# A change to a kernel

A Trainium2 kernel in Tile for eight cores. Each change is traced through the code before it is run; then its result is given, and at the end why.

## The inputs

From the reference program:

~~~python
D_MODEL = 1024
BATCH = 1
SEQ = 256
DEPTH = 2
D_MIX = D_MODEL
N_MIXERS = 4
D_GROUP = D_MIX // N_MIXERS
HEADS_PER_MIXER = 4
HEAD_DIM = D_GROUP // HEADS_PER_MIXER
POOL_WINDOWS = (2, 4, 8, 16)
CONV_WIDTH = 3
CHUNK = 128
D_FF = 2816
D_IN = D_GROUP * 7
SPLITS = tuple(D_GROUP * i for i in (1, 2, 3, 4, 5, 6))
ALPHA = (2 * DEPTH) ** 0.25
BETA = (8 * DEPTH) ** -0.25
LN_EPS = 1e-5
kernel_name = "hybrid_headgroup_fourier_pool_conv_gmlp_encoder"
_drawn_inputs = setup_float32
def setup_float32(seed: int = 0) -> dict:
    key = jax.random.key(0)
    ks = jax.random.split(key, 24)
    L = DEPTH
    def nrm(k, shape, scale):
        return jax.random.normal(k, shape, jnp.float32) * scale
    return {
        "x": nrm(ks[0], (BATCH, SEQ, D_MODEL), 1.0),
        "ffn1_w_gate": nrm(ks[1], (L, D_MODEL, D_FF), D_MODEL ** -0.5),
        "ffn1_w_up": nrm(ks[2], (L, D_MODEL, D_FF), D_MODEL ** -0.5),
        "ffn1_w_down": nrm(ks[3], (L, D_FF, D_MODEL), BETA * D_FF ** -0.5),
        "ln1_g": 1.0 + nrm(ks[4], (L, D_MODEL), 0.05),
        "ln1_b": nrm(ks[5], (L, D_MODEL), 0.02),
        "mix_w_in": nrm(ks[6], (L, D_MODEL, D_IN), D_MODEL ** -0.5),
        "pool_w": nrm(ks[7], (L, HEADS_PER_MIXER, HEAD_DIM, HEAD_DIM), HEAD_DIM ** -0.5),
        "pool_scale": 1.0 + nrm(ks[8], (L, D_GROUP), 0.1),
        "conv_w": nrm(ks[9], (L, CONV_WIDTH, D_GROUP), CONV_WIDTH ** -0.5),
        "gmlp_ln_g": 1.0 + nrm(ks[10], (L, D_GROUP), 0.05),
        "gmlp_ln_b": nrm(ks[11], (L, D_GROUP), 0.02),
        "gmlp_w_s": nrm(ks[12], (L, HEADS_PER_MIXER, CHUNK, CHUNK), CHUNK ** -0.5),
        "gmlp_b_s": 1.0 + nrm(ks[13], (L, HEADS_PER_MIXER, CHUNK), 0.02),
        "mix_w_out": nrm(ks[14], (L, D_MIX, D_MODEL), BETA * D_MIX ** -0.5),
        "ln2_g": 1.0 + nrm(ks[15], (L, D_MODEL), 0.05),
        "ln2_b": nrm(ks[16], (L, D_MODEL), 0.02),
        "ffn2_w_gate": nrm(ks[17], (L, D_MODEL, D_FF), D_MODEL ** -0.5),
        "ffn2_w_up": nrm(ks[18], (L, D_MODEL, D_FF), D_MODEL ** -0.5),
        "ffn2_w_down": nrm(ks[19], (L, D_FF, D_MODEL), BETA * D_FF ** -0.5),
        "ln3_g": 1.0 + nrm(ks[20], (L, D_MODEL), 0.05),
        "ln3_b": nrm(ks[21], (L, D_MODEL), 0.02),
    }
def setup_float32(seed=0):
    import zlib
    import numpy as np
    out = dict(_drawn_inputs(seed))
    spreads = {}
    factors = {'pool_scale': 10.966, 'gmlp_ln_g': 17.499, 'gmlp_ln_b': 43.366, 'gmlp_b_s': 22.001}
    for name, (base, spread) in spreads.items():
        noise = np.random.default_rng([zlib.crc32(name.encode()), seed]).standard_normal(out[name].shape)
        drawn = base * np.exp(spread * noise) if base else spread * noise
        out[name] = __import__('jax').numpy.asarray(drawn.astype(out[name].dtype))
    for name, factor in factors.items():
        out[name] = (out[name] * factor).astype(out[name].dtype)
    return out
def setup_inputs():
    return {k: jnp.asarray(v).astype(jnp.bfloat16) for k, v in setup_float32(0).items()}
~~~

## The kernel

This version passes the check below. Parts that the changes do not touch are left out, as marked.

~~~python
import numpy as np
import ml_dtypes
from concourse import mybir
import concourse.bass as bass
BF = mybir.dt.bfloat16
F32 = mybir.dt.float32
AF = mybir.ActivationFunctionType
ALU = mybir.AluOpType
ENG = mybir.EngineType
DEPTH = 2
D = 1024
FF = 352
FT = ((0, 128), (128, 128), (256, 96))
ALPHA = (2 * DEPTH) ** 0.25
EPS = 1e-5
GROUP = [list(range(8))]
NB = 6
YSPLIT = {(0, 1): 64, (1, 0): 64, (3, 1): 64, (4, 0): 64, (5, 1): 64}
ZSPLIT = {(1, 0): 64, (4, 0): 64}
def input_shard_spec():
    ax = ("core_a", "core_b", "hbm")
    return {
        "ffn1_w_gate": (None, None, ax),
        "ffn1_w_up": (None, None, ax),
        "ffn1_w_down": (None, ax, None),
        "ffn2_w_gate": (None, None, ax),
        "ffn2_w_up": (None, None, ax),
        "ffn2_w_down": (None, ax, None),
    }
def _tables():
# ... lines 31 to 48 left out
    for r in range(8):
        for j in range(3):
            for l in range(DEPTH):
                for q in range(2):
                    own[r, (2 * j + q) * 16 + l * 8 + r, 4 * j + 2 * l + q] = 1
    return dft_seq, dft_head, np.stack(bands).astype(bf), own.astype(bf)
def kernel(tc, ins, outs):
    nc = tc.nc
    V, A, G, PE, SP = nc.vector, nc.scalar, nc.gpsimd, nc.tensor, nc.sync
# ... lines 58 to 71 left out
    LNS = ("ln1", "ln2", "ln3")
    with tc.sbuf_pool(name="w", bufs=1) as wp, tc.sbuf_pool(name="xb", bufs=1) as xp, \
            tc.sbuf_pool(name="tmp", bufs=2) as tp, tc.psum_pool(name="ps", bufs=1) as pp:
        def T(shape, dt, name):
            return wp.tile(shape, dt, name=name)
        def psum(shape, dt, tag, bufs, name):
            return pp.tile(shape, dt, tag=tag, bufs=bufs, name=name)
        def gu_bank(shape, name, dt=F32):
            return psum(shape, dt, "gu", 3, name)
        def misc_bank(shape, name, dt=F32):
            return psum(shape, dt, "misc", 3, name)
        state = {"anchor": None}
        def load(dst, src):
            ins_ = SP.dma_start(out=dst, in_=src)
            if state["anchor"] is not None:
                tc.add_manual_dep(
                    ins_.ins, state["anchor"].ins.name,
                    mybir.DependencyInfo(mybir.DependencyClass.Sync, mybir.DependencyReason.DATA), reason="pace")
            return ins_
        identb = T([128, 128], BF, "identb")
        xn = T([128, 2, D], BF, "xn")
        A.dma_start(out=identb[:], in_=identb_d[:, :])
        SP.dma_start(out=xn[:, 0, :], in_=x_in[0, 0:128, :])
        SP.dma_start(out=xn[:, 1, :], in_=x_in[0, 128:256, :])
# ... lines 96 to 99 left out
        wd = [T([128, 3, D], BF, f"wd{i}") for i in range(4)]
        def ffn_loads(i):
            l, nm = i // 2, ("ffn1", "ffn2")[i % 2]
            g = ins[nm + "_w_gate"][l].rearrange("(k p) f -> p k f", p=128)
            u = ins[nm + "_w_up"][l].rearrange("(k p) f -> p k f", p=128)
            dn = ins[nm + "_w_down"][l]
            r = []
            for k in range(0, 8, 2):
                r.append(lambda k=k: load(wg[i][:, k:k + 2, :], g[:, k:k + 2, :]))
                r.append(lambda k=k: load(wu[i][:, k:k + 2, :], u[:, k:k + 2, :]))
            r.append(lambda: load(wd[i][:, 0, :], dn[0:128, :]))
            r.append(lambda: load(wd[i][:, 1, :], dn[128:256, :]))
            r.append(lambda: load(wd[i][0:96, 2, :], dn[256:352, :]))
            return r
        wap = [T([128, 8, 128], BF, f"wap{l}") for l in range(DEPTH)]
        wnf = [T([128, 8 * 352 + 32], BF, f"wn{l}") for l in range(DEPTH)]
        wn = [t[:, 0:8 * 352].rearrange("p (k f) -> p k f", k=8) for t in wnf]
# ... lines 117 to 132 left out
        def mix_loads(l):
            wi = ins["mix_w_in"][l].rearrange("(k p) c -> p k c", p=128)
            wo_d = ins["mix_w_out"][l].rearrange("(m r) d -> m r d", m=4)
            r = []
            r.append(lambda: load(wap[l][:, :, 0:64], wi[:, :, bass.ds(grp * 64, 64)]))
            r.append(lambda: load(wap[l][:, :, 64:128], wi[:, :, bass.ds(grp * 64 + 256, 64)]))
            for q in range(4):
                r.append(lambda q=q: load(wt[l][:, :, 32 * q:32 * q + 32], wi[:, :, bass.ds(pid * 32 + 256 * (q + 2), 32)]))
            for k in range(0, 8, 4):
                r.append(lambda k=k: load(wn[l][:, k:k + 4, 96:352], wi[:, k:k + 4, 1536:1792]))
            for p, m in enumerate((2, 0, 1, 3)):
                r.append(lambda p=p, m=m: load(wo[l][32 * p:32 * p + 32, :],
                                               wo_d[m:m + 1, bass.ds(pid * 32, 32), :].rearrange("o r d -> (o r) d")))
            return r
        warm = T([128, 512], BF, "warm")
        V.memset(warm[:], 0.0)
        ones_b = T([128, 1], BF, "ones_b")
        V.memset(ones_b[:], 1.0 / D)
        e_bs = T([128, 128], BF, "e_bs")
        V.memset(e_bs[:], 0.0)
        V.memset(e_bs[0:1, 96:128], 1.0)
        mhalf = T([128, 1], F32, "mhalf")
        V.memset(mhalf[:], -0.5)
        epsln = T([128, 1], F32, "epsln")
        V.memset(epsln[:], EPS / ALPHA ** 2)
        own_bc = T([96, 2, 128], BF, "own_bc")
        lm = [T([128, 128], BF, f"lm{h}") for h in range(2)]
        for h in range(2):
            V.memset(lm[h][:], 0.0)
            V.memset(lm[h][:, 3:4], 1.0)
        qall = [T([128, 416], BF, f"qall{h}") for h in range(2)]
        vn = [T([128, 128], BF, f"vn{h}") for h in range(2)]
        zc = T([128, 258], BF, "zc")
        gbx = T([128, 6, 2, 8], BF, "gbx")
        selx = T([96, 6, 128], BF, "selx")
        corrx = T([128, 6, 128], BF, "corrx")
        cctm = T([128, 4, 2, 128], BF, "cct")
        cct = [cctm[:, t] for t in range(3)]
        for t in (fold[0], bse):
            G.memset(t[:], 0.0)
        small = []
        for i, nm in enumerate(LNS):
            for j, q in enumerate(("g", "b")):
                small.append((lnr[(2 * i + j) * 16:(2 * i + j) * 16 + 16, :], ins[f"{nm}_{q}"].rearrange("l (k p) -> (l k) p", p=128)))
        small.append((ownsel[:], own_sel[bass.ds(gpid, 1), :, :].rearrange("o r c -> (o r) c")))
        small.append((fold[0][0:64, 0:64], dft_head[bass.ds(gpar, 1), :, :].rearrange("o c j -> (o c) j")))
        small.append((pw[64:128, :, :], ins["pool_w"][:, bass.ds(ggrp, 1), :, bass.ds(gpar * 32, 32)].rearrange("l o c j -> (o c) l j")))
        small.append((psc[64:128, :, :], ins["pool_scale"][None, :, bass.ds(gpid * 32, 32)].to_broadcast([64, DEPTH, 32])))
        for dst, src in small:
            G.dma_start(out=dst, in_=src)
        V.memset(selx[:], 0.0)
        for t in wnf:
            V.memset(t[:, 8 * 352:], 0.0)
        for t in (*wgf, *wuf):
            V.memset(t[:, 8 * FF:8 * FF + 32], 0.0)
        for t in (fold[1], *convd, *qall, *vn, zc, cctm):
            G.memset(t[:], 0.0)
        ml0, ml1 = mix_loads(0), mix_loads(1)
        big = ffn_loads(0) + ml0[:2] + ml0[6:8]
        for i, f in enumerate(big):
            f()
        late = []
        late.append((wsr[:], ins["gmlp_w_s"][:, bass.ds(grp, 1), :, :].rearrange("l o q k -> (o q) l k")))
        late.append((cw[32:64, :, :], ins["conv_w"][:, :, bass.ds(pid * 32, 32)].rearrange("l k c -> c l k")))
        late.append((bse[0:1, :, :], ins["gmlp_b_s"][:, bass.ds(grp, 1), :].rearrange("l o q -> o l q")))
        late.append((gmg[:], ins["gmlp_ln_g"][None, :, bass.ds(pid * 32, 32)].to_broadcast([128, DEPTH, 32])))
        late.append((gmb[:], ins["gmlp_ln_b"][None, :, bass.ds(pid * 32, 32)].to_broadcast([128, DEPTH, 32])))
        queue = ml0[2:6] + [lambda d=d: load(*d) for d in late]
        queue += [lambda: load(dseq[:], dft_seq[:, :].rearrange("(t p) c -> p t c", p=128)),
                 lambda: load(band[:], bands[bass.ds(grp, 1), :, :].rearrange("o (t p) c -> p (o t) c", p=128))]
        queue += ml0[8:] + ffn_loads(1)
        f2 = ffn_loads(2)
        f3 = ffn_loads(3)
        queue += f2 + ml1[:8] + f3[:6] + ml1[8:] + f3[6:]
        def pace(anchor, n):
            state["anchor"] = anchor
            for _ in range(n):
                if queue:
                    queue.pop(0)()
        corrg = [T([128, 2, 384], BF, f"corrg{i}") for i in range(2)]
        corrm = T([128, 512], BF, "corrm")
        lnown = T([128, 12], F32, "lnown")
        def bufs(shape, dt, nm):
            return [[xp.tile(shape, dt, name=f"{nm}{b}{h}") for h in range(2)] for b in range(NB)]
        def two(shape, dt, nm):
            t = [[xp.tile(shape, dt, name=f"{nm}{b}{h}") for h in range(2)] for b in range(2)]
            return [t[b % 2] for b in range(NB)]
        def cut(t, n):
            return [(t[:, 8 * c:8 * c + 8 * n].rearrange("p (r f) -> p r f", r=8), c, n) for c in range(0, 128, n)]
        ysend, yrecv = two([128, 8 * 128], BF, "ys"), bufs([128, 8 * 128], BF, "yr")
        zsend = two([128, 128], BF, "zs")
        zbuf = bufs([128, 8 * 128], BF, "zr")
        ypieces = {(b, h): (cut(ysend[b][h], YSPLIT.get((b, h), 128)), cut(yrecv[b][h], YSPLIT.get((b, h), 128)))
                   for b in range(NB) for h in range(2)}
        zpieces = {(b, h): cut(zbuf[b][h], ZSPLIT.get((b, h), 128)) for b in range(NB) for h in range(2)}
        zrecv = [[zbuf[b][h][:].rearrange("p (r f) -> p r f", r=8) for h in range(2)] for b in range(NB)]
        ssend, srecv = two([128, 2], F32, "ss"), bufs([128, 8, 2], F32, "sr")
        ends = [(0, 0, 128), (1, 0, 128)]
        osend = [xp.tile([n, 128], BF, name=f"os{i}") for i, (h, c, n) in enumerate(ends)]
        orecv = [xp.tile([n, 8, 128], BF, name=f"or{i}") for i, (h, c, n) in enumerate(ends)]
        esend = [xp.tile([n, 2], F32, name=f"es{i}") for i, (h, c, n) in enumerate(ends)]
        erecv = [xp.tile([n, 8, 2], F32, name=f"er{i}") for i, (h, c, n) in enumerate(ends)]
        shared = [t[:] for g_ in (yrecv, zbuf[:NB - 1], srecv[:NB - 1], [orecv, erecv]) for r in g_ for t in r]
        xt0 = xp.tile([128, 8, 256], BF, name="xt0")
        xres = [[xp.tile([128, 128], BF, name=f"xres{p}{h}") for h in range(2)] for p in range(2)]
        rows = [[xp.tile([128, 128], BF, name=f"rows{p}{h}") for h in range(2)] for p in range(2)]
        rbc = [[xp.tile([128, 128], BF, name=f"rbc{p}{h}") for h in range(2)] for p in range(2)]
        rs = [xp.tile([128, 1], F32, name=f"rs{h}") for h in range(2)]
        rsb = [xp.tile([128, 1], BF, name=f"rsb{h}") for h in range(2)]
        epsv = [xp.tile([128, 1], F32, name=f"epsv{h}") for h in range(2)]
        with tc.collective(replica_groups=GROUP, shared_outs=shared, sems=45) as cc, \
                tc.manual_schedule(engines={ENG.PE, ENG.DVE, ENG.Activation, ENG.Pool}):
            sem_i = [0]
            def exchange(dst, src, **kw):
                s = cc.sems[sem_i[0]]
                sem_i[0] += 1
                inc = cc.remote_dma_broadcast_einops(dst, src, remote_sem=s, **kw)
                cc.wait_inc(s, inc, acquire=[dst])
            def all_gather(dst, src):
                exchange(dst, src, repeat="R p f -> S p R f")
            def all_to_all(dst, src):
                exchange(dst, src, rearrange="R p S f -> S p R f")
            def warm_up(n):
                w = misc_bank([128, 512], "wps")
                for i in range(n):
                    PE.matmul(w[:], warm[:, 0:128], warm[:], start=True, stop=True)
            def initial():
                for h in range(2):
                    for kk in range(0, 8, 4):
                        t = misc_bank([128, 4, 128], "tps", BF)
                        for k in range(4):
                            PE.transpose(t[:, k, :], xn[:, h, (kk + k) * 128:(kk + k + 1) * 128], identb[:])
                        if kk:
                            A.activation(xt0[:, kk:kk + 4, 128 * h:128 * h + 128], t[:], AF.Copy)
                        else:
                            V.tensor_copy(xt0[:, kk:kk + 4, 128 * h:128 * h + 128], t[:])
            def prep_own():
                for h in range(2):
                    V.tensor_copy(xres[1][h][:].rearrange("p (o t) -> p o t", o=1), xt0[:, bass.ds(vpid, 1), 128 * h:128 * h + 128])
            def prep_lnown():
                o = misc_bank([128, 12], "ops")
                PE.matmul(o[:], lnr[:], ownsel[:], start=True, stop=True)
                V.tensor_copy(lnown[:], o[:])
            def prep_ln():
                t = gu_bank([128, 96], "tps", BF)
                PE.transpose(t[:], lnr[:], identb[0:96, 0:96])
                tv = t[:].rearrange("p (j q l k) -> p j l q k", j=3, q=2, l=DEPTH)
                for l in range(DEPTH):
                    V.tensor_copy(gbx[:, 3 * l:3 * l + 3, :, :], tv[:, :, l])
                V.tensor_copy(selx[:, 0:5, 2:4], ownsel[:, 0:10].rearrange("p (a q) -> p a q", q=2))
                for q in range(2):
                    V.tensor_copy(own_bc[:, q, :], ownsel[:, 10 + q:11 + q].to_broadcast([96, 128]))
            def prep_corrx():
                for a0, n in ((0, 4), (4, 2)):
                    t = misc_bank([128, 4, 128], "cps")
                    for a in range(n):
                        PE.matmul(t[:, a, :], selx[:, a0 + a, :], lnr[:], start=True, stop=True)
                    A.activation(corrx[:, a0:a0 + n, :], t[:, 0:n, :], AF.Copy)
            def prep_mix_small(l):
                if l:
                    G.tensor_copy(fold[l][0:64, 0:64], fold[0][0:64, 0:64])
                G.tensor_tensor(fold[l][64:128, 64:96], pw[64:128, l, :], psc[64:128, l, :], ALU.mult)
            def prep_mix_conv(l):
                cwf = tp.tile([64, 3], F32, name="cwf")
                if l:
                    G.tensor_copy(cwf[32:64, :], cw[32:64, l, :])
                else:
                    A.activation(cwf[32:64, :], cw[32:64, l, :], AF.Copy)
                for k in range(3):
                    if l:
                        G.tensor_scalar(convd[l][32:64, k, 0:32], identb[32:64, 32:64], cwf[32:64, k:k + 1], None, ALU.mult)
                    else:
                        A.activation(convd[l][32:64, k, 0:32], identb[32:64, 32:64], AF.Copy, scale=cwf[32:64, k:k + 1])
            class Fold:
                def __init__(self, l, bank):
                    self.l, self.bank = l, bank
                def t(self, kk):
                    t = self.bank([128, 4, 128], "tps", dt=BF)
                    for k in range(4):
                        PE.transpose(t[:, k, :], wap[self.l][:, kk + k, :], identb[:])
                    self.w = tp.tile([128, 4, 128], BF, name="wapt")
                    A.activation(self.w[:], t[:], AF.Copy)
                def m(self, kk):
                    f = self.bank([128, 4, 96], "fps")
                    for k in range(4):
                        PE.matmul(f[:, k, :], self.w[:, k, :], fold[self.l][:], start=True, stop=True)
                    if self.l == 0 and kk:
                        V.tensor_copy(wn[self.l][:, kk:kk + 4, 0:96], f[:])
                    else:
                        A.activation(wn[self.l][:, kk:kk + 4, 0:96], f[:], AF.Copy)
            def prep_mix_ws(l):
                t = misc_bank([128, 128], "tps", BF)
                PE.transpose(t[:], wsr[:, l, :], identb[:])
                A.activation(wst[l][:], t[:], AF.Copy)
            def y_bank(shape, name):
                return psum(shape, F32, "y", 2, name)
            def down_send(b, h, lhs, rhs, nk, scale, order, banks, mid=None, pre=None):
                src, dst = ypieces[b, h]
                ys = [[banks[2 * i + q]([128, 4, n], "yps") for q in range(2)] for i, (_, c, n) in enumerate(src)]
                first = None
                for k, i in order:
                    if mid is not None and k == nk - 1:
                        mid()
                        mid = None
                    _, c, n = src[i]
                    for q in range(2):
                        for d in range(4):
                            m = PE.matmul(ys[i][q][:, d, :], lhs(k, 4 * q + d), rhs(k)[:, c:c + n], start=(k == 0 and d == 0), stop=(k == nk - 1 and d == 3))
                            first = first or m
                if pre is not None:
                    pre()
                for i, (v, c, n) in enumerate(src):
                    V.tensor_scalar(v[:, 0:4, :], ys[i][0][:], scale, None, ALU.mult)
                    A.activation(v[:, 4:8, :], ys[i][1][:], AF.Copy, scale=scale)
                    all_to_all(dst[i][0], v)
                return first
            class Red:
                def __init__(self, b, h, j, l, corr_prev, end=None):
                    self.b, self.h, self.j, self.l, self.cp, self.end = b, h, j, l, corr_prev, end
                    self.c, self.n = (0, 128) if end is None else ends[end][1:]
                    self.pairs = {}
                def pair(self):
                    for v, c, n in ypieces[self.b, self.h][1]:
                        t = tp.tile([128, 4, n], BF, name=f"pair{n}")
                        V.tensor_tensor(t[:], v[:, 0:4, :], v[:, 4:8, :], ALU.add)
                        self.pairs[c] = t
                def sums(self, send=True, moments=True):
                    b, h, p = self.b, self.h, (self.b + 1) % 2
                    self.z, first = [], None
                    for _, c0, n0 in (zpieces[b, h] if self.end is None else ypieces[b, h][1]):
                        z = misc_bank([128, n0], "zps")
                        m = PE.matmul(z[:], identb[:], xres[p][h][:, c0:c0 + n0], start=True, stop=False)
                        first = first or m
                        if self.cp is not None:
                            PE.matmul(z[:], corrx[:, self.cp, :], rows[p][h][:, c0:c0 + n0], start=False, stop=False)
                        ys = [(v, c, n) for v, c, n in ypieces[b, h][1] if c0 <= c < c0 + n0]
                        for v, c, n in ys:
                            v, m = (self.pairs[c], 4) if c in self.pairs else (v, 8)
                            for r in range(m):
                                PE.matmul(z[:, c - c0:c - c0 + n], identb[:], v[:, r, :], start=False, stop=(r == m - 1 and c + n == c0 + n0))
                        self.z.append((z, c0, n0))
                        if self.end is None:
                            A.activation(zsend[b][h][:, c0:c0 + n0], z[:], AF.Copy, scale=lnown[:, self.col():self.col() + 1])
                    self.zb = tp.tile([128, 2, 128], BF, name="zb")
                    if send:
                        self.send()
                    if moments:
                        self.moments()
                    return first
                def col(self):
                    return 4 * self.j + 2 * self.l
                def moments(self):
                    for z, c, n in self.z:
                        A.activation(self.zb[:, 0, c:c + n], z[:], AF.Copy)
                        A.activation(self.zb[:, 1, c:c + n], z[:], AF.Square)
                        if self.end is not None:
                            A.activation(zsend[self.b][self.h][:, c:c + n], z[:], AF.Copy, scale=lnown[:, self.col():self.col() + 1])
                def send(self):
                    b, h = self.b, self.h
                    if self.end is None:
                        for v, c, n in zpieces[b, h]:
                            all_gather(v, zsend[b][h][:, c:c + n])
                def stats(self):
                    b, h, c, n = self.b, self.h, self.c, self.n
                    snd, rcv = (ssend[b][h], srecv[b][h]) if self.end is None else (esend[self.end], erecv[self.end])
                    s = misc_bank([n, 2], "sps")
                    for i in range(2):
                        PE.matmul(s[:, i:i + 1], self.zb[:, i, c:c + n], ones_b[:], start=True, stop=True)
                    V.tensor_copy(snd[:], s[:])
                    all_gather(rcv[:], snd[:])
            def chain_steps(b, h):
                st = tp.tile([128, 2], F32, name="st")
                V.tensor_reduce(st[:], srecv[b][h][:].rearrange("p r s -> p s r"), mybir.AxisListType.X, ALU.add)
                yield
                msq = tp.tile([128, 1], F32, name="msq")
                V.scalar_tensor_tensor(msq[:], st[:, 0:1], st[:, 0:1], epsln[:], ALU.mult, ALU.subtract)
                yield
                var = tp.tile([128, 1], F32, name="var")
# ... lines 411 to 419 left out
            def run(*gens):
                gens = list(gens)
                while gens:
                    gens = [g for g in gens if next(g, gens) is not gens]
            def chain(b, h):
                run(chain_steps(b, h))
            def chain_bc(b, h, act=False):
                p = b % 2
                t = misc_bank([128, 128], "bps")
                first = PE.matmul(t[:], lm[h][:], identb[:], start=True, stop=True)
                A.activation(rows[p][h][:], t[:], AF.Copy)
                t = misc_bank([128, 128], "bps")
                PE.matmul(t[:], rsb[h][:].to_broadcast([128, 128]), identb[:], start=True, stop=True)
                if act:
                    A.activation(rbc[p][h][:], t[:], AF.Copy)
                else:
                    V.tensor_copy(rbc[p][h][:], t[:])
                return first
            def residual(b, h):
                p = b % 2
                V.tensor_tensor(xres[p][h][:], zsend[b][h][:], rbc[p][h][:], ALU.mult)
            class Ffn:
                def __init__(self, b, i):
                    self.b, self.i, self.g, self.ht, self.e = b, i, {}, {}, {}
                def mm(self, h, t, j, ps=None):
                    f0, fn = FT[t]
                    zs = zpieces[self.b - 1, h]
                    ps = range(len(zs)) if ps is None else ps
                    if (h, t) not in self.g:
                        self.g[h, t] = gu_bank([128, 2, 128], "gps")
                    g, w = self.g[h, t], (wgf, wuf)[j][self.i]
                    first = None
                    for i in ps:
                        z, c, n = zs[i]
                        for k in range(8):
                            m = PE.matmul(g[:, j, c:c + n], w[:, k * FF + f0:k * FF + f0 + 128], z[:, k, :], start=(i == 0 and j == 0 and k == 0), stop=False)
                            first = first or m
                    return first
                def gu(self, h, t, ps=None):
                    m = self.mm(h, t, 0, ps)
                    self.mm(h, t, 1, ps)
                    return m
                def corr_mm(self, t, bank=misc_bank):
                    f0 = FT[t][0]
                    c = bank([128, 2, 2], "gbps")
                    first = None
                    for j, w in enumerate((wgf, wuf)):
                        for k in range(8):
                            m = PE.matmul(c[:, j, :], w[self.i][:, k * FF + f0:k * FF + f0 + 128], gbx[:, self.b - 1, :, k], start=(j == 0 and k == 0), stop=(j == 1 and k == 7))
                            first = first or m
                    V.tensor_copy(cct[t][:, :, 0:2], c[:])
                    return first
                def corr_t(self, t0, n):
                    c = psum([128, 2, 2, 128], F32, "y", 2, "cps")
                    for t in range(n):
                        for j in range(2):
                            PE.matmul(c[:, j, t, :], cct[t0 + t][:, j, :], identb[:], start=(t == 0 and j == 0), stop=(t == n - 1 and j == 1))
                    A.activation(corrg[self.b % 2][:, :, 128 * t0:128 * (t0 + n)].rearrange("p j (t c) -> p j t c", c=128), c[:, :, 0:n, :], AF.Copy)
                def prep_corr(self):
                    for t in range(3):
                        self.corr_mm(t)
                    self.corr_t(0, 2)
                    self.corr_t(2, 1)
                def corr(self, h, t):
                    f0, fn = FT[t]
                    p = (self.b - 1) % 2
                    for j in range(2):
                        PE.matmul(self.g[h, t][:, j, :], corrg[self.b % 2][:, j, 128 * t:128 * t + 128], rows[p][h][:], start=False, stop=(j == 1))
                def ep(self, h, t):
                    f0, fn = FT[t]
                    p = (self.b - 1) % 2
                    if h not in self.ht:
                        self.ht[h] = tp.tile([128, 3, 128], BF, name="ht")
                    g = self.g.pop((h, t))
                    tg = tp.tile([128, 128], BF, name=f"tg{t}")
                    tu = tp.tile([128, 128], BF, name=f"tu{t}")
                    sg = tp.tile([128, 128], BF, name=f"sg{t}")
# ... lines 497 to 500 left out
                def ht_(self, h, t):
                    fn = FT[t][1]
                    tu, sg = self.e.pop(t)
                    V.tensor_tensor(self.ht[h][0:fn, t, :], tu[0:fn, :], sg[0:fn, :], ALU.mult)
                def first_gu(self, h, ks):
                    i = self.i
                    if ks[0] == 0:
                        self.g[h] = [(misc_bank if h else gu_bank)([128, 2, 128], "gps0") for _ in range(3)]
                    for t, (f0, fn) in enumerate(FT):
                        for j in range(2):
                            for k in ks:
                                PE.matmul(self.g[h][t][0:fn, j, :], wg[i][:, k, f0:f0 + fn] if j == 0 else wu[i][:, k, f0:f0 + fn],
                                          xt0[:, k, 128 * h:128 * h + 128], start=(k == 0 and j == 0), stop=(k == 7 and j == 1))
                def first_ep(self, h):
                    ht = tp.tile([128, 3, 128], BF, name="ht")
                    self.ht[h] = ht
                    for t, (f0, fn) in enumerate(FT):
                        sg = tp.tile([128, 128], BF, name=f"sg{t}")
                        g = self.g[h][t]
                        A.activation(sg[0:fn, :], g[0:fn, 0, :], AF.Silu)
                        V.tensor_tensor(ht[0:fn, t, :], g[0:fn, 1, :], sg[0:fn, :], ALU.mult)
                def down(self, h, mid=None, pre=None):
                    ht, i = self.ht[h], self.i
                    if self.b == 0 and h:
                        order, banks = tuple((k, i) for i in range(2) for k in range(3)), (gu_bank, gu_bank, y_bank, y_bank)
                    elif (self.b, h) in YSPLIT:
                        order, banks = ((0, 0), (0, 1), (1, 0), (2, 0), (1, 1), (2, 1)), (y_bank, y_bank, gu_bank, gu_bank)
                    else:
                        order, banks = ((0, 0), (1, 0), (2, 0)), (y_bank, y_bank)
                    return down_send(self.b, h, lambda k, d: wd[i][0:FT[k][1], k, d * 128:(d + 1) * 128],
                                     lambda k: ht[0:FT[k][1], k, :], 3, 0.5 / ALPHA, order, banks, mid, pre)
# ... lines 532 to 567 left out
                def second_half(self, red, n1, n2, mid):
# ... lines 569 to 583 left out
                    self.corr(1, 2)
                    red.sums(moments=False)
                    self.ep(1, 2)
                    red.moments()
                    self.ht_(1, 2)
                    pace(self.down(1, mid=lambda: (mid[1](), red.stats())), n2)
                    residual(p, 1)
                def half(self, h, red, n1, n2, mid=(), pre=None):
                    mid = list(mid)
                    def between():
                        if mid:
                            mid.pop(0)()
                    split = len(zpieces[self.b - 1, h]) > 1
                    if (h, 0) in self.g:
                        pace(self.mm(h, 0, 1), n1)
                    else:
                        pace(self.gu(h, 0, (0,)), n1)
                        chain(self.b - 1, h)
                    if pre is not None:
# ... lines 603 to 623 left out
                    if red is not None:
                        red.sums(moments=False)
                    self.ep(h, 2)
                    if red is not None:
# ... lines 628 to 631 left out
                    if h == 0:
                        self.mm(1, 0, 0)
                        c1 = chain_steps(self.b - 1, 1)
                        for _ in range(4):
                            next(c1)
                    pace(self.down(h, mid=red.stats if red is not None else None), n2)
                    if c1 is not None:
                        run(c1)
                    residual(self.b - 1, h)
            class Mix:
                def __init__(self, b, l):
                    self.b, self.l, self.cc = b, l, None
                    self.n, self.t, self.gbu, self.y, self.yt, self.bst, self.mv, self.fv, self.hs, self.vt = ({} for _ in range(10))
                def projt(self, h, ks=range(8)):
                    l, z = self.l, zrecv[self.b - 1][h]
                    if ks[0]:
                        t = self.t[h]
                    else:
                        t = gu_bank([128, 128], "tpp") if h == 0 else psum([128, 128], F32, "y", 2, "tpp")
                    first = None
                    for k in ks:
                        m = PE.matmul(t[:], wt[l][:, k, :], z[:, k, :], start=(k == 0), stop=False)
                        first = first or m
                    self.t[h] = t
                    return first
                def prep_corr(self, ts=range(4), bank=misc_bank):
                    l = self.l
                    if self.cc is None:
                        self.cc, self.left = bank([128, 4, 2], "gbps"), 32
                    c = self.cc
                    for t in ts:
                        for k in range(8):
                            w = wt[l][:, k, :] if t == 0 else wnf[l][:, k * 352 + 128 * (t - 1):k * 352 + 128 * t]
                            PE.matmul(c[:, t, :], w, gbx[:, self.b - 1, :, k], start=(self.left == 32), stop=(self.left == 1))
                            self.left -= 1
                    return c
                def prep_corr_e(self, c):
                    V.tensor_copy(cctm[:, :, 0, 0:2], c[:])
                def prep_corr_t(self):
                    c = misc_bank([128, 4, 128], "cps")
                    for t in range(4):
                        PE.matmul(c[:, t, :], cctm[:, t, 0, :], identb[:], start=(t == 0), stop=(t == 3))
                    A.activation(corrm[:], c[:], AF.Copy)
                def projn(self, h, ks=range(8)):
                    l, z = self.l, zrecv[self.b - 1][h]
                    n = gu_bank([128, 352], "nps") if ks[0] == 0 else self.n[h]
                    first = None
                    for k in ks:
                        m = PE.matmul(n[:], z[:, k, :], wn[l][:, k, :], start=(k == 0), stop=False)
                        first = first or m
                    self.n[h] = n
                    return first
                def ep_n(self, h):
                    p = (self.b - 1) % 2
                    PE.matmul(self.n[h][:], rows[p][h][:], corrm[:, 128:480], start=False, stop=True)
                def ep_t(self, h):
                    p = (self.b - 1) % 2
                    PE.matmul(self.t[h][:], corrm[:, 0:128], rows[p][h][:], start=False, stop=True)
                def stat(self, h):
                    n = self.n[h]
                    self.bst[h] = tp.tile([128, 6], F32, name="bst")
                    V.bn_stats(self.bst[h][:], n[:, 96:352])
                def fpool(self, h):
                    n = self.n[h]
                    A.activation(qall[h][:, 32:416].rearrange("p (a c) -> p a c", c=128)[:, :, 0:32],
                                 n[:, 0:96].rearrange("p (a c) -> p a c", c=32), AF.Copy, scale=rs[h][:])
                def aggr(self, h):
                    self.mv[h] = tp.tile([128, 2], F32, name="mv")
                    V.bn_aggr(self.mv[h][:], self.bst[h][:])
                def norm(self, h):
                    ve = tp.tile([128, 1], F32, name="ve")
                    V.tensor_tensor(ve[:], self.mv[h][:, 1:2], epsv[h][:], ALU.add)
                    self.fv[h] = tp.tile([128, 1], F32, name="fv")
                    G.tensor_tensor(self.fv[h][:], ve[:], mhalf[:], ALU.pow)
                def gates(self, h):
                    p = (self.b - 1) % 2
                    tt = tp.tile([128, 128], BF, name=f"tt{h}")
                    V.tensor_tensor(tt[:], self.t.pop(h)[:], rbc[p][h][:], ALU.mult)
                    self.hs[h] = tp.tile([64, 128], BF, name="hs")
                    A.activation(self.hs[h][32:64, :], tt[64:96, :], AF.Copy)
                    self.gbu[h] = tt
                def val(self, h):
                    l, n = self.l, self.n.pop(h)
                    self.vt[h] = tp.tile([128, 32], F32, name="vt")
                    V.scalar_tensor_tensor(self.vt[h][:], n[:, bass.ds(vpid * 32 + 96, 32)], self.mv[h][:, 0:1], gmg[:, l, :], ALU.subtract, ALU.mult)
                def conv(self, h):
                    V.tensor_tensor(zc[32:64, 1 + 128 * h:129 + 128 * h], self.gbu[h][32:64, :], self.hs[h][32:64, :], ALU.mult)
                def vnorm(self, h):
                    V.scalar_tensor_tensor(vn[h][:, 96:128], self.vt[h][:], self.fv[h][:], gmb[:, self.l, :], ALU.mult, ALU.add)
                def ones(self, h):
                    for q in (32, 64):
                        A.activation(self.gbu[h][q:q + 32, :], warm[q:q + 32, 0:128], AF.Copy, bias=1.0)
                def fill_bank(self, late=False):
                    self.fb = gu_bank([128, 512], "fps2") if late else psum([128, 512], F32, "y", 2, "fps2")
                def fill(self, n):
                    for i in range(n):
                        PE.matmul(self.fb[:], warm[:, 0:128], warm[:], start=True, stop=True)
                def out_a(self, h, s):
                    l = self.l
                    c = slice(128 * h, 128 * h + 128)
                    if s == 0:
                        self.y[h] = misc_bank([128, 128], "yp")
                        PE.matmul(self.y[h][:], e_bs[:], bse[:, l, :], start=True, stop=False)
                    y = self.y[h]
                    PE.matmul(y[:], qall[s][:, 0:128], dseq[:, s, 128 * h:128 * h + 128], start=False, stop=False)
                    PE.matmul(y[:], qall[s][:, 128:256], dseq[:, s, 256 + 128 * h:384 + 128 * h], start=False, stop=False)
                    PE.matmul(y[:], qall[s][:, 224:352], band[:, s, c], start=False, stop=False)
                def out_b(self, h):
                    l, y = self.l, self.y[h]
                    for k in range(3):
                        PE.matmul(y[:], convd[l][:, k, :], zc[:, k + 128 * h:k + 128 * h + 128], start=False, stop=False)
                    PE.matmul(y[:], vn[h][:], wst[l][:], start=False, stop=True)
                    yt = tp.tile([128, 128], BF, name="yt")
                    V.tensor_tensor(yt[:], y[:], self.gbu[h][:], ALU.mult)
                    self.yt[h] = yt
                def down(self, h):
                    l, yt = self.l, self.yt[h]
                    n = len(ypieces[self.b, h][0])
                    return down_send(self.b, h, lambda k, d: wo[l][:, d * 128:(d + 1) * 128], lambda k: yt[:], 1, 1.0 / ALPHA,
                                     [(0, i) for i in range(n)], (gu_bank, misc_bank) if h else (y_bank, y_bank, gu_bank, gu_bank))
            warm_up(5)
            initial()
            prep_own()
            f0 = Ffn(0, 0)
            f0.first_gu(0, (0, 1))
            f0.first_gu(1, (0, 1))
            f0.first_gu(0, (2, 3))
            f0.first_gu(1, (2, 3))
            f0.first_gu(0, (4, 5))
            f0.first_gu(0, (6, 7))
            f0.first_ep(0)
            f0.first_gu(1, (4, 5))
            f0.first_gu(1, (6, 7))
            f0.first_ep(1)
            prep_mix_small(0)
            f0.down(0)
            pace(f0.down(1), 2)
            prep_lnown()
            fd = Fold(0, misc_bank)
            fd.t(0)
            prep_ln()
            r0, pend = Red(0, 0, 0, 0, None), Red(0, 1, 0, 0, None)
            mx = Mix(1, 0)
            pace(r0.sums(), 7)
            fd.m(0)
            fd.t(4)
            mx.prep_corr((2,), gu_bank)
            r0.stats()
            pend.sums(False)
            pend.send()
            fd.m(4)
            mx.prep_corr((3,))
            mx.prep_corr((1,))
            b = 1
            for l in range(DEPTH):
                if l:
                    mx = Mix(b, l)
                c0, c1 = chain_steps(b - 1, 0), chain_steps(b - 1, 1)
                if l:
                    cc_ = mx.prep_corr()
                    pace(mx.projt(0), 4)
                    next(c0)
                    mx.prep_corr_e(cc_)
                    run(c0)
                    mx.prep_corr_t()
                    pend.sums()
                    mx.projn(0, range(5))
                    pend.stats()
                    chain_bc(b - 1, 0)
                    mx.projn(0, range(5, 8))
                    mx.fill_bank()
                    mx.ep_n(0)
                    mx.ep_t(0)
                    pace(mx.projn(1), 6)
                    for _ in range(3):
                        next(c1)
                    mx.stat(0)
                    mx.fpool(0)
                    next(c1)
                    mx.aggr(0)
                    run(c1)
                    mx.norm(0)
                    mx.projt(1, range(4))
                    chain_bc(b - 1, 1)
                    mx.projt(1, range(4, 8))
                    mx.gates(0)
                    mx.val(0)
                    mx.ep_n(1)
                    mx.ep_t(1)
                    mx.stat(1)
                    mx.fpool(1)
                    mx.gates(1)
                    mx.aggr(1)
                    mx.conv(0)
                    mx.norm(1)
                    mx.vnorm(0)
                    mx.ones(0)
                else:
                    mx.projn(0, range(1))
                    pace(mx.projn(0, range(1, 3)), 9)
                    next(c0)
                    pend.stats()
                    mx.projn(0, range(3, 8))
                    prep_mix_conv(0)
                    next(c0)
                    next(c0)
                    mx.prep_corr_e(mx.prep_corr((0,)))
                    prep_mix_ws(0)
                    mx.prep_corr_t()
# ... lines 841 to 846 left out
                    mx.fill_bank()
                    pace(mx.projt(0), 3)
                    run(c1)
                    chain_bc(b - 1, 0)
                    pace(mx.projn(1, range(3, 5)), 2)
                    mx.ep_n(0)
                    mx.stat(0)
# ... lines 854 to 883 left out
                mx.out_b(1)
                mx.down(0)
                mx.down(1)
                if not l:
                    prep_corrx()
# ... lines 889 to 897 left out
                if not l:
                    f.corr_mm(0, y_bank)
                ra.sums()
                f.corr_mm(1, y_bank)
                rb.sums(False)
                ra.stats()
                rb.send()
                f.corr_mm(2, y_bank)
                if not l:
                    prep_mix_small(1)
                b += 1
                pend = None
                prev = DEPTH + l
                blocks = [(2 * l + 1, 2, l)]
                if l + 1 < DEPTH:
                    blocks.append((2 * l + 2, 0, l + 1))
                for n, (i, j, ll) in enumerate(blocks):
                    last = i == 3
                    extra = [] if n else [lambda: f.corr_t(0, 2), lambda: f.corr_t(2, 1)]
                    if len(blocks) > 1 and n == 1:
                        fd = Fold(l + 1, misc_bank)
                        extra = [lambda: fd.t(0), lambda: fd.m(0), lambda: fd.t(4), lambda: (fd.m(4), prep_mix_ws(l + 1))]
                    if n:
                        f.first_half(2, 6, extra, pend)
                    else:
                        f.half(0, None, 8, 2, extra[:2], rb.stats)
                    red = Red(b, 0, j, ll, prev, 0 if last else None)
                    if n:
                        f.second_half(red, 5, 0, extra[2:])
                    else:
                        f.half(1, red, 4, 0, extra[2:])
                    pend = Red(b, 1, j, ll, prev, 1 if last else None)
                    prev = DEPTH * j + ll
                    b += 1
                    if n + 1 < len(blocks):
                        f = Ffn(b, blocks[n + 1][0])
            gb_bc = xp.tile([128, 2, 128], F32, name="gb_bc")
# ... lines 935 to 938 left out
            def finish(e):
                h, c, n = ends[e]
                zt = gu_bank([n, 128], "ops")
                PE.matmul(zt[:], zsend[NB - 1][h][:, c:c + n], identb[:], start=True, stop=True)
                yield
                st = tp.tile([128, 2], F32, name="st")
                V.tensor_reduce(st[0:n, :], erecv[e][:].rearrange("p r s -> p s r"), mybir.AxisListType.X, ALU.add)
                yield
                msq = tp.tile([128, 1], F32, name="msq")
                V.scalar_tensor_tensor(msq[0:n, :], st[0:n, 0:1], st[0:n, 0:1], epsln[0:n, :], ALU.mult, ALU.subtract)
                yield
                var = tp.tile([128, 1], F32, name="var")
                V.tensor_tensor(var[0:n, :], st[0:n, 1:2], msq[0:n, :], ALU.subtract)
                rstd = tp.tile([128, 1], F32, name="rstd")
                G.tensor_tensor(rstd[0:n, :], var[0:n, :], mhalf[0:n, :], ALU.pow)
                nm = tp.tile([128, 1], F32, name="nm")
                V.tensor_scalar(nm[0:n, :], st[0:n, 0:1], -1.0, None, ALU.mult)
                yield
                w = tp.tile([128, 128], F32, name="wl")
# ... lines 958 to 960 left out
            def gather_out(e, c, n):
                all_gather(orecv[e][c:c + n], osend[e][c:c + n])
# ... lines 963 to 965 left out
            mx.fill(3)
            pend.sums()
            pend.stats()
            run(finish(1))
            for e, c, n in ((0, 0, 128), (1, 0, 64), (1, 64, 64)):
# ... lines 971 to 974 left out
~~~

## The check

Each version is built for the chip and then run in the instruction-level simulator with its race detector on. The run must end, and the outputs must be finite and agree with the reference within bounds. A version can fail by a data race, a semaphore race, a deadlock, NaN or inf, wrong values, a read of memory that it has not written, or a refusal by the build. The simulator fills memory that was never written with NaN and refuses most reads of bytes that still belong to an earlier tile. Tile gives a tile its slot at its first write; tiles of one tag take their slots in the order in which the code first writes them, while other ready work may be reordered; a deadlock over slots is found when the kernel is built. The race detector takes semaphore waits and drains, with what follows from them, as order. Queue order serves between TensorE's matmuls and transposes, except in the row-tile case below; on another engine it does not order a compute instruction's write after an earlier compute instruction's read, whatever the distance. It also counts as data races, when nothing orders them, two engines on one PSUM bank and 32-partition quadrant, reads included; two matmuls from different row tiles of one tiling mode into one bank and quadrant; and two Pool instructions in which different Q7 cores both read or both write the same 16 partitions, the cores being counted from each operand's start partition. A wait on an engine's compute instruction covers its earlier compute instructions. Most reads of SBUF or PSUM bytes last written under another tensor's name are refused, padding included.

## Change 1, to the kernel above

~~~diff
--- before.py
+++ after.py
@@ -188,7 +188,7 @@
         for t in (fold[1], *convd, *qall, *vn, zc, cctm):
             G.memset(t[:], 0.0)
         ml0, ml1 = mix_loads(0), mix_loads(1)
-        big = ffn_loads(0) + ml0[:2] + ml0[6:8]
+        big = ffn_loads(0) + ml0[:2] + ml0[6:8] + ml0[2:3]
         for i, f in enumerate(big):
             f()
         late = []
@@ -197,7 +197,7 @@
         late.append((bse[0:1, :, :], ins["gmlp_b_s"][:, bass.ds(grp, 1), :].rearrange("l o q -> o l q")))
         late.append((gmg[:], ins["gmlp_ln_g"][None, :, bass.ds(pid * 32, 32)].to_broadcast([128, DEPTH, 32])))
         late.append((gmb[:], ins["gmlp_ln_b"][None, :, bass.ds(pid * 32, 32)].to_broadcast([128, DEPTH, 32])))
-        queue = ml0[2:6] + [lambda d=d: load(*d) for d in late]
+        queue = ml0[3:6] + [lambda d=d: load(*d) for d in late]
         queue += [lambda: load(dseq[:], dft_seq[:, :].rearrange("(t p) c -> p t c", p=128)),
                  lambda: load(band[:], bands[bass.ds(grp, 1), :, :].rearrange("o (t p) c -> p (o t) c", p=128))]
         queue += ml0[8:] + ffn_loads(1)
@@ -308,15 +308,18 @@
                     self.l, self.bank = l, bank
                 def t(self, kk):
                     t = self.bank([128, 4, 128], "tps", dt=BF)
+                    first = None
                     for k in range(4):
-                        PE.transpose(t[:, k, :], wap[self.l][:, kk + k, :], identb[:])
+                        m = PE.transpose(t[:, k, :], wap[self.l][:, kk + k, :], identb[:])
+                        first = first or m
                     self.w = tp.tile([128, 4, 128], BF, name="wapt")
                     A.activation(self.w[:], t[:], AF.Copy)
+                    return first
                 def m(self, kk):
                     f = self.bank([128, 4, 96], "fps")
                     for k in range(4):
                         PE.matmul(f[:, k, :], self.w[:, k, :], fold[self.l][:], start=True, stop=True)
-                    if self.l == 0 and kk:
+                    if self.l == 0:
                         V.tensor_copy(wn[self.l][:, kk:kk + 4, 0:96], f[:])
                     else:
                         A.activation(wn[self.l][:, kk:kk + 4, 0:96], f[:], AF.Copy)
@@ -765,22 +768,21 @@
             f0.first_ep(1)
             prep_mix_small(0)
             f0.down(0)
-            pace(f0.down(1), 2)
+            f0.down(1)
             prep_lnown()
             fd = Fold(0, misc_bank)
-            fd.t(0)
+            pace(fd.t(0), 2)
             prep_ln()
             r0, pend = Red(0, 0, 0, 0, None), Red(0, 1, 0, 0, None)
             mx = Mix(1, 0)
-            pace(r0.sums(), 7)
+            r0.sums()
             fd.m(0)
             fd.t(4)
-            mx.prep_corr((2,), gu_bank)
+            pace(pend.sums(False), 6)
             r0.stats()
-            pend.sums(False)
             pend.send()
+            mx.prep_corr((2, 3), gu_bank)
             fd.m(4)
-            mx.prep_corr((3,))
             mx.prep_corr((1,))
             b = 1
             for l in range(DEPTH):
~~~

### Trace

Step 1. The hunks, in order.
- `big` gains `ml0[2:3]`. This is the q=0 load of `wt[0][:, :, 0:32]`, issued on SP with no anchor.
- `queue` starts from `ml0[3:6]`, one item shorter.
- `Fold.t` returns its first transpose. No buffer is altered.
- `Fold.m` for layer 0 evacuates both halves on Vector: a PSUM `fps` tile (misc) into `wn[0][:, kk:kk+4, 0:96]`.
- Prologue pacing: 2 loads now hang on `fd.t(0)` and 6 on `pend.sums(False)`; before, 2 hung on `f0.down(1)` and 7 on `r0.sums()`.
- Prologue order: `pend.sums(False)` moves before `r0.stats()`. `prep_corr((2,))` and `prep_corr((3,))` become one `prep_corr((2, 3), gu_bank)`, placed before `fd.m(4)`.

Step 2. Are any loads lost or repeated? The old queue began with 4 `wt` loads and 5 late loads, and 2+7 = 9 were popped in the prologue. Now one is issued at once and 2+6 = 8 are popped from a queue of 3+5 at its head, the same nine items. The following `pace(..., 9)` therefore starts at `dseq` in both versions. Nothing is lost. The early load goes to its own columns 0:32 of `wt[0]`. The `wt` allocation is in a left-out part, and none of the printed memsets names `wt`.

Step 3. Is the anchor legal? `load` uses `state["anchor"].ins.name`. `first = first or m` keeps the first `PE.transpose` result, the kind of handle `first` holds for matmuls elsewhere. `Red.sums` returns its first matmul. `pend.sums(False)` waits for `yrecv[0][1]`, sent by `f0.down(1)`. That send needs none of the eight paced loads, so no cycle forms through the anchor. The first printed reader of `wt` is `prep_corr((0,))`, in the layer-0 branch, after all the pops.

Step 4. Does the exchange order shift a semaphore? `exchange` takes `cc.sems[sem_i[0]]` in call order. Old: z of `r0`, stats of `r0`, z of `pend`. New: `r0.sums` sends, `pend.sums(False)` sends nothing, `r0.stats` gathers, `pend.send()` gathers. The indices are unchanged.

Step 5. Slots of `misc`, 3 banks, first writes in order: `ops`, `tps` of t(0), `zps` of r0, `fps` of m(0), `tps` of t(4), `zps` of pend, `sps`, `fps` of m(4). Each has its reader emitted right after its writers: `ops` by a Vector copy, `tps` by an activation, `zps` by the send scaling and `moments`, `fps` now by Vector. No tile needs a fourth slot while three are held open.
Tag `zb` in `tp` has 2 slots: r0 and pend. `r0.stats()` reads the first while the second is live, which fits. `wapt` also has 2, for t(0) and t(4).
In `gu`, `prep_ln` uses one slot and `gbps` holds one until `prep_corr_e`, as one persistent tile `self.cc`.

Step 6. Is `Fold.m` legal on Vector? The input is one fp32 PSUM tensor and the output is bf16 in SBUF. The Trainium skill's PSUM page allows VectorE to read PSUM, and the narrow-write restriction concerns writes into PSUM only. It closes.

Step 7. The flags of `prep_corr`. `self.left` starts at 32, so start falls on the first matmul, t=2, k=0. After `(2, 3)` it is 16, after `(1,)` 8, after `(0,)` 0, with stop on the last. The group stays whole, and each t has its own columns of `c`.

Step 8. What does `prep_corr((2, 3))` read? The stationary operand is `wnf[l][:, k * 352 + 128 * (t - 1):k * 352 + 128 * t]`.
- t=2, k=0: columns 128:256. k=7: 2592:2720. Within a row of 352 this is 128:256, covered by the loads `wn[l][:, k:k + 4, 96:352]`, both of which are `ml0[6:8]` in `big`.
- t=3, k=0: columns 256:384. A row ends at 352, so the last 32 columns, 352:384, are row k=1's columns 0:32.
- t=3, k=3: columns 1312:1440, of which 1408:1440 are row 4's 0:32.
- t=3, k=6: columns 2368:2496, of which 2464:2496 are row 7's 0:32.
- t=3, k=7: columns 2720:2848. The tail 2816:2848 is zeroed by `V.memset(t[:, 8 * 352:], 0.0)`.

Step 9. Who writes columns 0:32 of rows 1 to 7? The loads start at column 96. The memset touches only 2816 onward. The remaining printed writer is `Fold.m`, `wn[self.l][:, kk:kk + 4, 0:96]`. `fd.m(0)` covers rows 0 to 3, so the overhang for k=0,1,2 is written. Rows 4 to 7 come from `fd.m(4)`.
Old order: `fd.m(4)`, then `prep_corr((3,))`. New order: `mx.prep_corr((2, 3), gu_bank)`, `fd.m(4)`. The kernel runs under `tc.manual_schedule` with PE and DVE listed, and a dependency goes from an earlier write to a later read; here the write is later in the code. It can only be held behind the read. For k=3,4,5,6 the t=3 matmul therefore reads 32 columns that nothing has written.

Step 10. Could these bytes be harmless, since they are padding? `wnf[0]` is a tile of the one-buffer pool `w` with its own name, so no printed earlier tile supplies the bytes, and never-written memory holds NaN.
The stationary columns 96:128 give output partitions 96..127 of `c[:, 3, :]`. `prep_corr_e` copies them into `cctm[:, 3, 0, 0:2]`. `prep_corr_t` then contracts over those partitions with `identb`. Each output column sums over all 128 partitions, and NaN times 0 is NaN, so rows 0 and 1 of `c[:, 3, :]` are NaN in every column. `corrm[:, 384:512]` follows, and `ep_n` uses `corrm[:, 128:480]`. The padding is not isolated, so the values would also reach the output.

Step 11. The remaining place is `prep_corr((1,))`, reading columns 0:128 of each row after `fd.m(4)`. That read is fully written. Lines 117 to 132 are left out; the explicit tail memset of `wnf` would be needless if the whole tile were cleared there, but the lines themselves are not visible.

Step 12. Weighing. Loads, semaphores, slots and engine legality close. The t=3 read ahead of `fd.m(4)` does not, and it occurs on every schedule. The first event is the matmul reading unwritten weight columns; NaN in `corrm` and the outputs is its consequence. The forecast is a failure as a read of never-written memory, with NaN as the alternative name for the same fault.

Verdict before the run: it reads memory that it has not written, or goes out of bounds (chance of passing: 4 in 100).

### Result

The version read memory that it had not written, or went out of bounds.

~~~text
concourse.bass_interp.WorkerFailure: Worker process crashed during simulation: 1 (exit code 1), 2 (exit code 1), 3 (exit code 1), 5 (exit code 1), 6 (exit code 1), 7 (exit code 1), 8 (exit code 1)
Worker 1 raised RuntimeError: Attempt to read data for sbuf tensor wn0_131 (id: 22) accessed memory that's partially uninitialized
(The other workers' errors are in this exception's `raised`, and on stderr.)
~~~

## Trying a fix

Step 9 found it: `wn0_131` is `wnf[0]`, and t=3 of `prep_corr((2, 3), gu_bank)` overhangs into columns 0:32 of rows 4 to 7 before `fd.m(4)` writes them. Only t=3 must follow that write; t=2 may stay ahead.

~~~diff
--- before.py
+++ after.py
@@ -782,6 +782,7 @@
             r0.stats()
             pend.send()
-            mx.prep_corr((2, 3), gu_bank)
+            mx.prep_corr((2,), gu_bank)
             fd.m(4)
+            mx.prep_corr((3,))
             mx.prep_corr((1,))
             b = 1
~~~

Columns 128:256 of every row are loaded before t=2 needs them, and both `Fold.m` halves and the tail memset now precede t=3. The count of 32 matmuls still gives one start and one stop, and no slot is added. The remaining risk is in what the first fault may have hidden: the moved anchors and the earlier `pend.sums(False)`. Both closed in the trace, so a pass is likely. Chance of passing: 90 in 100.

The patched version passed the check.

The patched version passed in the simulator, though it was not run on a chip. The patch cures the fault and gives up only the joined call, with t=3 ahead of `fd.m(4)`. Moving `fd.m(4)` before `prep_corr((2, 3), gu_bank)` is another place to mend, untested. "Only t=3 must follow that write" is too narrow: t=1 reads columns 0:128 of every row, and already followed it.

## Why change 1 failed

A read is ordered behind writes that stand earlier in the code, so every byte of the slice needs its writer before the matmul. That a read of unwritten bytes fails is in the check's text and the message; that Tile puts no later write before an earlier read follows from how it tracks dependencies in code order. Before the change, `fd.m(4)` stood ahead of `mx.prep_corr((3,))`, which protected the overhang.

A chip could be harmed too, by the code: leftover NaN or inf bits in the unwritten columns would reach `corrm[:, 384:512]`, which `ep_n` uses up to 480; finite leftovers meet identity zeros.

The trace in hindsight. The forecast was right. Steps 8 and 9 decided it, and they hold: the column ranges of t=3, and the writer `fd.m(4)` placed after the read. Step 11 rested on lines left out, 117 to 132; the result settles that doubt, since a clear of `wnf[0]` there would have prevented this message. The patched version keeps the pacing, the Vector evacuation and the moved `pend.sums(False)`, so what steps 2 to 6 conclude about them agrees with its pass in the simulator.

To carry over. When a matmul that reads a weight tile in 128-wide slices across rows whose width is no multiple of 128 is moved earlier, find who has written every byte of each moved slice by then, including the overhang of a row's last slice into the next row.
